# Hybrid attention block with differential heads and a squared-ReLU feed-forward

A Trainium2 kernel in Tile, and a series of changes to it. Each change is traced through the code, then its result is given.

The kernel runs over four token tiles of 512 columns and eight head groups, of which four are differential. The fp32 operands of the weight, score and value matmuls are split into a high and a low float32r part, and TensorE adds their products in PSUM. In a differential stage, VectorE reduces score chunks from two `ps` slots into `row` tiles with a running minimum, ScalarE exponentiates them, and `weigh` transposes blocks through three `pt` slots and applies the values. `finish` sums squares per head, `head_rms` turns them into row factors that pass through `r_scr` to `out_proj`, and a feed-forward with a squared ReLU follows. The framework derives the waits for data dependencies from the order in which accesses are traced; helpers such as `defer`, `tick` and the generators decide that order.

## The inputs

The reference program's inputs, by name, type and shape:

~~~text
x: float32 [1, 2048, 1024]
norm1_g: float32 [1, 1024]
w_in: float32 [1, 1024, 3072]
lambda_q1: float32 [1, 64]
lambda_k1: float32 [1, 64]
lambda_q2: float32 [1, 64]
lambda_k2: float32 [1, 64]
diff_subln_g: float32 [1, 128]
sb_norm_g: float32 [1, 64]
w_out: float32 [1, 1024, 1024]
norm2_g: float32 [1, 1024]
w_up: float32 [1, 1024, 4096]
w_down: float32 [1, 4096, 1024]
final_norm_g: float32 [1024]
~~~

## The kernel

This version passes the check below. Parts that the changes do not touch are left out, as marked.

~~~python
import math
from contextlib import ExitStack
import concourse.bass as bass
import concourse.tile as tile
from concourse import mybir
from concourse._compat import with_exitstack
from concourse.masks import make_identity
F32 = mybir.dt.float32
F32R = mybir.dt.float32r
I32 = mybir.dt.int32
BF16 = mybir.dt.bfloat16
AF = mybir.ActivationFunctionType
ALU = mybir.AluOpType
PSUM = bass.MemoryType.PSUM
DRAM = bass.MemoryType.DRAM
P = 128
S = 2048
D = 1024
DB = D // P
DFF = 4096
TW = 512
NT = S // TW
NG = 8
NDIFF = 4
NHEADS = 12
EPS = 1e-6
LAMBDA_INIT = 0.8 - 0.6 * math.exp(-0.0)
BIG = 1.0e30
ROOT_MAX = math.sqrt(3.4028234663852886e38 / 128)
LAM_MAX = 1.0e33
FW = 2
HW = 1024
TLS = False
WLOOK = 2
SLOOK = 2
WRB = 3
WPB = 2
XSG = 4
XSM = 2
XW = 2
XW2 = 2
XLD = 4
VD = 4
VDEF = 6
BAL = 1
CW = 512
CPT = 9
CPC = (1,)
MSQ = 1
T0T = True
HSD = 24
T0U = 2
HP = 50
OTB = 1
RW = "tile"
LAG = 3
ATB = 4
KB = 5
VB = 5
PSS = 2
PST = 3
PSO = 1
PSP = 2
ROWB = 5
TMPB = 6
LA_D = 1
LA_S = 3
MARG = 0.3
DEL_D = 0.6
DEL_S = 0.1
ALR = 0
MSD = 20
STD = 12
MXS = 5
MX0 = 6
TDR = 5
TDF = 12
NFO = 10.0
FW1 = 8
TSP = 2
T0M = 8
T0P = 8
HWT = 3
F0W = 6
P1S = 4
PPU = 2
def f32(ap):
    return ap.bitcast(F32)
@with_exitstack
def hybrid_block(ctx, tc, xT, n1g, w_in, lq1, lk1, lq2, lk2, subg, sbg, w_out, n2g, w_up, w_down, fg, outT):
    nc = tc.nc
    PE, V, A, G = nc.tensor, nc.vector, nc.scalar, nc.gpsimd
    const = ctx.enter_context(tc.tile_pool(name="const", bufs=1))
    dram = ctx.enter_context(tc.tile_pool(name="dram", bufs=1, space=DRAM))
    small = ctx.enter_context(tc.tile_pool(name="small", bufs=6))
    ident = const.tile([P, P], F32, name="ident")
    make_identity(nc, ident)
    identb = const.tile([P, P], BF16, name="identb")
    ones = const.tile([P, P], F32, name="ones")
    G.memset(ones, 1.0)
    sel = const.tile([P, 4], F32, name="sel")
# ... lines 102 to 105 left out
    selr = const.tile([P, 4], F32R, name="selr")
    V.tensor_copy(selr, sel)
    onesr = const.tile([P, P], F32R, name="onesr")
    V.tensor_copy(onesr, ones)
    def load_vec(src, name, shape):
        t = const.tile(shape, F32, name=name)
        nc.sync.dma_start(t, src)
        return t
    g1t = load_vec(n1g, "g1t", [P, DB])
    g2t = const.tile([P, DB], F32, name="g2t")
    gft = const.tile([P, DB], F32, name="gft")
    gain_d = const.tile([P, 1], F32, name="gain_d")
    gain_s = const.tile([P, 1], F32, name="gain_s")
    neg_lam = const.tile([P, 1], F32, name="neg_lam")
    lam_inv = const.tile([P, 1], F32, name="lam_inv")
    lam_row = const.tile([96, 1], F32, name="lam_row")
    def late_consts():
        nc.sync.dma_start(g2t, n2g)
        nc.sync.dma_start(gft, fg)
        nc.sync.dma_start(gain_d, subg)
        V.tensor_scalar(out=gain_d, in0=gain_d, scalar1=1.0 - LAMBDA_INIT, scalar2=None, op0=ALU.mult)
        nc.sync.dma_start(gain_s[0:64], sbg)
        nc.sync.dma_start(gain_s[64:128], sbg)
        le = const.tile([P, 2], F32, name="le")
        for n, (qv, kv_) in enumerate(((lq1, lk1), (lq2, lk2))):
            qt = small.tile([P, 64], F32, name="lqt", bufs=1)
            kt = small.tile([P, 64], F32, name="lkt", bufs=1)
            nc.sync.dma_start(qt, qv.to_broadcast([P, 64]))
            nc.sync.dma_start(kt, kv_.to_broadcast([P, 64]))
            V.tensor_mul(qt, qt, kt)
            V.reduce_sum(out=le[:, n:n + 1], in_=qt, axis=mybir.AxisListType.X)
        A.activation(out=le, in_=le, func=AF.Exp)
        V.tensor_tensor(out=neg_lam, in0=le[:, 1:2], in1=le[:, 0:1], op=ALU.subtract)
        V.tensor_scalar(out=neg_lam, in0=neg_lam, scalar1=-LAMBDA_INIT, scalar2=None, op0=ALU.add)
        V.tensor_scalar(out=neg_lam, in0=neg_lam, scalar1=LAM_MAX, scalar2=-LAM_MAX, op0=ALU.min, op1=ALU.max)
        V.scalar_tensor_tensor(out=lam_inv, in0=neg_lam, scalar=-1.0, in1=neg_lam, op0=ALU.mult, op1=ALU.max)
        V.tensor_scalar(out=lam_inv, in0=lam_inv, scalar1=1.0, scalar2=None, op0=ALU.max)
        V.reciprocal(out=lam_inv, in_=lam_inv)
        V.memset(lam_row, 1.0)
        V.tensor_copy(lam_row[0:8 * NDIFF], lam_inv[0:8 * NDIFF])
    k_scr = [[dram.tile([P, 1024], F32, name=f"ks{t}_{g}") for g in range(NG)] for t in range(NT - 1)]
    v_scr = [[dram.tile([P, 1024], F32, name=f"vs{t}_{g}") for g in range(NG)] for t in range(NT - 1)]
    o_scr = [[dram.tile([P, TW], F32, name=f"os{t}_{g}") for g in range(NG)] for t in range(NT)]
    ms_scr = [dram.tile([NHEADS, TW], F32, name=f"ms{t}") for t in range(NT)]
    l_scr = [[dram.tile([TW], F32, name=f"ls{t}_{g}") for g in range(NDIFF)] for t in range(NT)]
    r_scr = [dram.tile([NHEADS, TW], F32, name=f"rs{t}") for t in range(NT)]
    h_scr = [[dram.tile([P, TW], F32, name=f"hs{t}_{d}") for d in range(DB)] for t in range(NT)]
    wrp = ctx.enter_context(tc.tile_pool(name="wrp", bufs=WRB))
    wp = ctx.enter_context(tc.tile_pool(name="wp", bufs=WPB))
    xp = ctx.enter_context(tc.tile_pool(name="xp", bufs=1))
    bcp = ctx.enter_context(tc.tile_pool(name="bcp", bufs=1))
    tpa = ctx.enter_context(tc.tile_pool(name="tpa", bufs=TMPB))
    ps_p = ctx.enter_context(tc.tile_pool(name="ps_p", bufs=PSP, space=PSUM))
    sqs0 = bcp.tile([P, TW], F32, name="sqs0")
    rb2 = []
    ps_x = []
    def rsqrt(v, n, p=P, table=True):
        r = small.tile([P, 64], F32, name="rs_r", bufs=1)[:p, :n]
        t = small.tile([P, 64], F32, name="rs_t", bufs=1)[:p, :n]
        if table:
            A.activation(out=t, in_=v, func=AF.Sqrt)
            V.reciprocal(out=r, in_=t)
        else:
            V.tensor_scalar(out=t.bitcast(I32), in0=v.bitcast(I32), scalar1=1, scalar2=None, op0=ALU.logical_shift_right)
            V.tensor_scalar(out=r.bitcast(I32), in0=t.bitcast(I32), scalar1=-1, scalar2=0x5F3759DF, op0=ALU.mult, op1=ALU.add)
        for _ in range(1 if table else 3):
            V.tensor_tensor(out=t, in0=v, in1=r, op=ALU.mult)
            V.scalar_tensor_tensor(out=t, in0=t, scalar=-0.5, in1=r, op0=ALU.mult, op1=ALU.mult)
            V.scalar_tensor_tensor(out=r, in0=t, scalar=1.5, in1=r, op0=ALU.add, op1=ALU.mult)
        return r
    def rstd_rows(sq, out, pool, tag, table=True):
        nb = out.shape[-1] // P
        ps = pool.tile([P, TW], F32, tag=tag, name="ps_sum")
        for b in range(nb):
            PE.matmul(ps[:, b:b + 1], lhsT=sq[:, b * P:(b + 1) * P], rhs=ones[:, 0:1], start=True, stop=True)
        v = small.tile([P, nb], F32, name="rs_v")
        V.tensor_scalar(out=v, in0=ps[:, 0:nb], scalar1=1.0 / D, scalar2=EPS, op0=ALU.mult, op1=ALU.add)
        r = rsqrt(v, nb, table=table)
        rh = small.tile([P, nb], F32R, name="rs_h")
        rl = small.tile([P, nb], F32, name="rs_l")
        V.tensor_copy(rh, r)
        V.tensor_tensor(out=rl, in0=r, in1=f32(rh), op=ALU.subtract)
        dh = tpa.tile([P, TW], F32R, tag="tmp", name="dgh")
        dl = tpa.tile([P, TW], F32R, tag="tmp", name="dgl")
# ... lines 190 to 193 left out
        ps2 = pool.tile([P, TW], F32, tag=tag, name="ps_bc")
# ... lines 195 to 199 left out
    light = [A]
    def copy(out, in_):
        if light[0] is A:
            A.copy(out, in_)
        else:
            V.tensor_copy(out, in_)
    def subtract(out, in0, in1):
        (G if light[0] is A and not sub_v[0] else V).tensor_tensor(out=out, in0=in0, in1=in1, op=ALU.subtract)
    def load_w(src, pool, tag, parts=1):
        wr = wrp.tile([P, D], F32, tag="wr", name="wr")
        if len(src.shape) == 3:
            src = src.rearrange("p a c -> p (a c)")
        n = D // parts
        for c in range(0, D, n):
            nc.sync.dma_start(wr[:, c:c + n], src[:, c:c + n])
        return wr, pool, tag, n
    def split_w(wr, pool, tag, n):
        wh = pool.tile([P, D], F32R, tag=tag + "h", name=tag + "h")
        wl = pool.tile([P, D], F32R, tag=tag + "l", name=tag + "l")
        for c in range(0, D, n):
            copy(wh[:, c:c + n], wr[:, c:c + n])
            G.tensor_tensor(out=wl[:, c:c + n], in0=wr[:, c:c + n], in1=f32(wh[:, c:c + n]), op=ALU.subtract)
        return wh, wl
    def cols(g):
        return (4 + g, g, 8 + g) if g < NDIFF else (12 + g, 8 + g, 16 + g)
    w_srcs = [w_in[c] for _ in range(NT) for g in range(NG) for c in cols(g)]
    w_srcs += [w_out[d] for _ in range(NT) for d in range(DB)]
# ... lines 227 to 229 left out
    def fill_w():
        while len(w_raw) < WLOOK and w_next[0] < len(w_srcs):
            w_raw.append(load_w(w_srcs[w_next[0]], wp, "w"))
            w_next[0] += 1
        while len(w_got) < SLOOK and w_raw:
            w_got.append(split_w(*w_raw.pop(0)))
    def next_w():
        fill_w()
        return w_got.pop(0)
    def mm3(ps, w, cs, xh, xl, start, stop):
        wh, wl = w
        PE.matmul(ps, lhsT=wh[:, cs], rhs=xh, start=start, stop=False)
        PE.matmul(ps, lhsT=wh[:, cs], rhs=xl, start=False, stop=False)
        PE.matmul(ps, lhsT=wl[:, cs], rhs=xh, start=False, stop=stop)
    def blk(d):
        return slice(d * P, (d + 1) * P)
    later = []
    def defer(fn, steps):
        later.append([steps, fn])
    def tick():
        for it in list(later):
            it[0] -= 1
            if it[0] <= 0:
                later.remove(it)
                it[1]()
    def flush():
        while later:
            later.pop(0)[1]()
    def run_later(gen, steps):
        def go():
            if next(gen, 0) != 0:
                defer(go, steps)
        defer(go, steps)
    def out_proj(T, mixed, sqs):
        for g in range(NG):
            rb = tpa.tile([P, TW], F32, tag="tmp", name="rb")
            if g < NDIFF:
                nc.sync.dma_start(rb, r_scr[T][g:g + 1, :].to_broadcast([P, TW]))
            else:
# ... lines 269 to 271 left out
            ot = tpa.tile([P, TW], F32, tag="tmp", name="om")
# ... lines 273 to 282 left out
        for d in range(DB):
            w = next_w()
            xr = tpa.tile([P, TW], F32, tag="tmp", name="xr")
            nc.sync.dma_start(xr, xT[blk(d), T * TW:(T + 1) * TW])
            ps = ps_p.tile([P, TW], F32, tag="pp", name="ps_h")
# ... lines 288 to 294 left out
            else:
                sq = tpa.tile([P, TW], F32, tag="tmp", name="sq")
                A.activation(out=sq, in_=xr, func=AF.Square)
                V.tensor_tensor(out=sqs, in0=sqs, in1=sq, op=ALU.add)
        run_later(rstd_rows(sqs, rb2[T], ps_x[0], "px"), STD)
    def head_stats(T):
        v = small.tile([96, 64], F32, name="msv", bufs=1)
        l = small.tile([96, 64], F32, name="msl", bufs=1)
        G.memset(l, 1.0)
        nc.sync.dma_start(v, ms_scr[T].rearrange("h (b t) -> (h b) t", t=64))
        for g in range(NDIFF):
            nc.sync.dma_start(l[8 * g:8 * g + 8], l_scr[T][g].rearrange("(b t) -> b t", t=64))
        defer(lambda: head_rms(T, v, l), HSD)
    def head_rms(T, v, l):
        q = small.tile([96, 64], F32, name="msq", bufs=1)
        fits = small.tile([96, 64], F32, name="msf", bufs=1)
        V.tensor_scalar(out=l, in0=l, scalar1=lam_row[:, 0:1], scalar2=None, op0=ALU.mult)
        V.tensor_scalar(out=fits, in0=l, scalar1=ROOT_MAX, scalar2=1.8e19, op0=ALU.mult, op1=ALU.min)
        V.tensor_tensor(out=fits, in0=fits, in1=fits, op=ALU.mult)
        V.tensor_tensor(out=fits, in0=v, in1=fits, op=ALU.is_le)
        V.tensor_tensor(out=q, in0=l, in1=l, op=ALU.mult)
        V.scalar_tensor_tensor(out=v, in0=q, scalar=EPS, in1=v, op0=ALU.mult, op1=ALU.add)
        r = rsqrt(v, 64, 96, table=False)
        V.scalar_tensor_tensor(out=r, in0=r, scalar=lam_row[:, 0:1], in1=fits, op0=ALU.mult, op1=ALU.mult)
        nc.sync.dma_start(r_scr[T].rearrange("h (b t) -> (h b) t", t=64), r)
    def xtiles(n):
        return (xp.tile([P, TW], F32R, tag=f"xh{n}", name=f"xh{n}"),
                xp.tile([P, TW], F32R, tag=f"xl{n}", name=f"xl{n}"))
    with ExitStack() as pa:
        acon = pa.enter_context(tc.tile_pool(name="acon", bufs=1))
        qp = pa.enter_context(tc.tile_pool(name="qp", bufs=2))
        kp = pa.enter_context(tc.tile_pool(name="kp", bufs=KB))
        vp = pa.enter_context(tc.tile_pool(name="vp", bufs=VB))
        rowp = pa.enter_context(tc.tile_pool(name="rowp", bufs=ROWB))
        atp = pa.enter_context(tc.tile_pool(name="atp", bufs=ATB))
        ap_ = pa.enter_context(tc.tile_pool(name="ap", bufs=2))
        ps_s = pa.enter_context(tc.tile_pool(name="ps_s", bufs=PSS, space=PSUM))
        ps_t = pa.enter_context(tc.tile_pool(name="ps_t", bufs=PST, space=PSUM))
        ps_o = pa.enter_context(tc.tile_pool(name="ps_o", bufs=PSO, space=PSUM))
        base = acon.tile([P, S], F32, name="base")
        maskb = acon.tile([P, P], BF16, name="maskb")
        G.iota(base, pattern=[[-1, S]], base=S - P, channel_multiplier=1, allow_small_or_imprecise_dtypes=True)
        def attention_consts():
            V.tensor_copy(identb, ident)
            A.activation(out=base, in_=base, func=AF.Abs)
            G.memset(base[0:64, S - 64:S], BIG)
            G.memset(maskb, 0.0)
            G.affine_select(out=maskb, in_=maskb, compare_op=ALU.is_gt, fill=-BIG, base=0, pattern=[[-1, P]],
                            channel_multiplier=1)
        rbx, xs = {}, {}
        q2t, qlt, kt, vt = {}, {}, {}, {}
        def x_stats(T, tiles=None):
            rbx[T] = ap_.tile([P, TW], F32, tag="rbx", name="rbx")
            sqs = sqs0
            raws = []
            def load(d):
                raws.append(tpa.tile([P, TW], F32, tag="tmp", name="xraw"))
                nc.sync.dma_start(raws[d], xT[blk(d), T * TW:(T + 1) * TW])
# ... lines 353 to 355 left out
            for d in range(DB):
# ... lines 357 to 359 left out
                sq = sqs if d == 0 else tpa.tile([P, TW], F32, tag="tmp", name="sq")
                if tiles is not None and d % 2 == 0:
                    G.tensor_tensor(out=sq, in0=raw, in1=raw, op=ALU.mult)
                else:
                    A.activation(out=sq, in_=raw, func=AF.Square)
                if d > 0:
                    V.tensor_tensor(out=sqs, in0=sqs, in1=sq, op=ALU.add)
                yield
            if tiles is None:
                for _ in range(XW):
                    yield
            for _ in rstd_rows(sqs, rbx[T], ps_t, "pt", T == 0 and T0T):
                for _ in range(1 if tiles is not None else XW2):
                    yield
        first_stats = []
        next_x = []
        v_left = {}
        def load_x(T):
            if T == 0:
                rows = [rowp.tile([P, 2064], F32, tag="row", name="xrow") for _ in range(2)]
                raws = {d: rows[d // 4][:, (d % 4) * TW:(d % 4 + 1) * TW] for d in range(DB)}
                stats = x_stats(0, raws)
                for d in range(DB):
                    nc.sync.dma_start(raws[d], xT[blk(d), 0:TW])
                    split_x(d, raws[d])
                    next(stats)
                first_stats.append(stats)
                return
            raws = []
            for d in range(DB + XLD):
                if d < DB:
                    raws.append(tpa.tile([P, TW], F32, tag="tmp", name="xraw"))
                    nc.sync.dma_start(raws[d], xT[blk(d), T * TW:(T + 1) * TW])
                if d >= XLD:
                    split_x(d - XLD, raws[d - XLD])
                yield
        def split_x(d, raw):
            h, lo = xs[d] = xtiles(d)
            A.activation(out=h, in_=raw, func=AF.Copy, scale=g1t[:, d:d + 1])
            V.scalar_tensor_tensor(out=lo, in0=raw, scalar=g1t[:, d:d + 1], in1=f32(h), op0=ALU.mult, op1=ALU.subtract)
        def project(T, g):
            diff = g < NDIFF
            if g == 0:
# ... lines 403 to 407 left out
                else:
                    for _ in next_x.pop():
                        pass
            stats = x_stats(T + 1) if g == XSG and T + 1 < NT else None
            late = None
            kk = kp.tile([P, 1024], F32R, tag="k", name="k")
            vv = vp.tile([P, 1024], F32R, tag="v", name="v")
            kt[T, g, T], vt[T, g, T] = kk, vv
            for t in (range(T) if diff else range(T - 1, -1, -1)):
                for tt, pool, scr, nm in ((kt, kp, k_scr, "k"), (vt, vp, v_scr, "v")):
                    k2 = pool.tile([P, 1024], F32R, tag=nm, name=nm)
                    nc.sync.dma_start(f32(k2), scr[t][g])
                    tt[T, g, t] = k2
            q2 = qp.tile([P, 2, TW], F32R, tag="q2", name="q2")
            ql = qp.tile([P, TW], F32R, tag="ql", name="ql")
            q2t[T, g], qlt[T, g] = q2, ql
            def evacuate(n, ps):
                tmp = scaled(T, ps, 1.0 if n != 1 else -0.125 * 4.0 ** (g + 1) if diff else 0.125)
                halves = ((slice(0, 64), slice(64, 128)), (slice(64, 128), slice(0, 64)))
                if n == 0:
                    for m, (hf, ot) in enumerate(halves):
                        ms_ = slice(m * TW, (m + 1) * TW)
                        copy(kk[hf, ms_], tmp[hf])
                        subtract(kk[ot, ms_], tmp[hf], f32(kk[hf, ms_]))
                    if T < NT - 1:
                        nc.sync.dma_start(k_scr[T][g], f32(kk))
                elif n == 1:
                    for m, (hf, ot) in enumerate(halves):
                        copy(q2[hf, m, :], tmp[hf])
                        subtract(ql[hf, :], tmp[hf], f32(q2[hf, m, :]))
                        V.tensor_copy(q2[ot, m, :], f32(q2[hf, m, :]))
                else:
                    v_left[T, g] = lambda: transpose_v(T, g, vv, tmp)
                    defer(lambda: values_of(T, g), VDEF)
            for n in range(3):
                w = next_w()
                if T == 0 and g == 0 and n == 1:
                    attention_consts()
                    late_consts()
                ps = ps_p.tile([P, TW], F32, tag="pp", name="ps_proj")
                for d in range(DB):
                    mm3(ps, w, blk(d), xs[d][0], xs[d][1], d == 0, d == DB - 1)
                    yield
                    if stats is not None and d % XSM == XSM - 1:
                        if next(stats, 0) == 0:
                            stats = None
# ... lines 454 to 471 left out
        def values_of(T, g):
            fn = v_left.pop((T, g), None)
            if fn is not None:
                fn()
        def scaled(T, ps, by):
            tmp = tpa.tile([P, TW], F32, tag="tmp", name="pj")
            if by == 1.0:
                V.tensor_tensor(out=tmp, in0=ps, in1=rbx[T], op=ALU.mult)
            else:
                V.scalar_tensor_tensor(out=tmp, in0=ps, scalar=by, in1=rbx[T], op0=ALU.mult, op1=ALU.mult)
            return tmp
        def transpose_v(T, g, vv, vf):
            pt = ps_t.tile([P, TW], F32, tag="pt", name="ps_vt")
            for b in range(TW // P):
                PE.transpose(pt[:, blk(b)], vf[:, blk(b)], ident)
            if g < NDIFF:
                v4 = vv.rearrange("p (b s c) -> p b s c", s=2, c=P)
                hi, lo = v4[:, :, 0, :], v4[:, :, 1, :]
                src = pt.rearrange("p (b c) -> p b c", c=P)
            else:
                v4 = vv.rearrange("p (b s c) -> p b s c", s=4, c=64)
                hi, lo = v4[:, :, 0::3, :], v4[:, :, 1:3, :]
                src = pt.rearrange("p (b s c) -> p b s c", s=2, c=64)
            A.copy(hi, src)
            V.tensor_tensor(out=lo, in0=src, in1=f32(hi), op=ALU.subtract)
            if T < NT - 1:
                nc.sync.dma_start(v_scr[T][g], f32(vv))
        def scores(T, g, m, qb, c, n, diag):
            kv = kt[T, g, c]
            q2, ql = q2t[T, g], qlt[T, g]
            ps = ps_s.tile([P, TW], F32, tag="ps", name="ps_sc")
            r = slice(64 * m, 64 * m + 64)
            PE.matmul(ps[:, :n], lhsT=q2[:, m, blk(qb)], rhs=kv[:, m * TW:m * TW + n], start=True, stop=False)
            PE.matmul(ps[:, :n], lhsT=ql[r, blk(qb)], rhs=kv[r, m * TW:m * TW + n], start=False, stop=not diag)
            if diag:
                PE.matmul(ps[:, n - P:n], lhsT=identb, rhs=maskb, start=False, stop=True)
            return ps
        todo = []
        MSP = {0: (ps_p, "pp"), 1: (ps_t, "pt"), 2: (ps_s, "ps"), 3: (ps_o, "po")}[MSQ]
        def weigh(T, g, po, kbs, getter, diff, m, last_kb, first, last, done):
            values_of(T, g)
            for n0 in range(0, len(kbs), 2):
                part = kbs[n0:n0 + 2]
                pt = ps_t.tile([P, TW], F32, tag="pt", name="ps_at")
                spans, o = [], 0
                for kb in part:
                    qqs = (1,) if kb == last_kb else (0, 1)
                    spans.append((kb, o, qqs))
                    for qq in qqs:
                        PE.transpose(pt[:, o:o + P], getter(qq, kb), ident)
                        o += P
                ah = atp.tile([P, TW], F32R, tag="ah", name="ah")
                al = atp.tile([P, TW], F32R, tag="al", name="al")
                A.copy(ah[:, :o], pt[:, :o])
                if diff and ALR and (n0 // 2) % ALR == 0:
                    A.copy(f32(al[:, :o]), pt[:, :o])
                    G.tensor_tensor(out=al[:, :o], in0=f32(al[:, :o]), in1=f32(ah[:, :o]), op=ALU.subtract)
                else:
                    V.tensor_tensor(out=al[:, :o], in0=pt[:, :o], in1=f32(ah[:, :o]), op=ALU.subtract)
                def apply(spans=spans, ah=ah, al=al, n0=n0, part=part):
                    if first and n0 == 0:
                        po["po"] = next_po()
                    for kb, so, qqs in spans:
                        w = len(qqs) * P
                        dst = po["po"][:, qqs[0] * P:2 * P]
                        vv = vt[T, g, kb // 4][:, (kb % 4) * 256:(kb % 4 + 1) * 256]
                        st = first and n0 == 0 and kb == part[0]
                        sp = last and n0 + 2 >= len(kbs) and kb == part[-1]
                        if diff:
                            PE.matmul(dst, lhsT=vv[:, 0:P], rhs=ah[:, so:so + w], start=st, stop=False)
                            PE.matmul(dst, lhsT=vv[:, 0:P], rhs=al[:, so:so + w], start=False, stop=False)
                            PE.matmul(dst, lhsT=vv[:, P:2 * P], rhs=ah[:, so:so + w], start=False, stop=sp)
                        else:
                            PE.matmul(dst, lhsT=vv[:, blk(m)], rhs=ah[:, so:so + w], start=st, stop=False)
                            PE.matmul(dst, lhsT=vv[:, blk(m)], rhs=al[:, so:so + w], start=False, stop=sp)
                if n0 + 2 < len(kbs):
                    todo.append(apply)
                else:
                    todo.append(lambda: (apply(), done()))
                yield
                if len(todo) > LAG:
                    todo.pop(0)()
                    yield
        def finish(T, g, j, ot):
            tok = j * 256
            nc.sync.dma_start(o_scr[T][g][:, tok:tok + 256], ot)
            sq = ap_.tile([P, 256], F32, tag="osq", name="osq", bufs=1)
            sh = ap_.tile([P, 256], F32R, tag="osh", name="osh", bufs=1)
            sl = ap_.tile([P, 256], F32R, tag="osl", name="osl", bufs=1)
            A.activation(out=sq, in_=ot, func=AF.Square, scale=lam_inv if g < NDIFF else 1.0)
            A.copy(sh, sq)
            V.tensor_tensor(out=sl, in0=sq, in1=f32(sh), op=ALU.subtract)
            s2, h0, nh = (selr[:, 0:2], g, 1) if g < NDIFF else (selr[:, 2:4], 4 + 2 * (g - 4), 2)
            def sums():
                ps = MSP[0].tile([P, TW], F32, tag=MSP[1], name="ps_ms")
                PE.matmul(ps[0:2, 0:256], lhsT=s2, rhs=sh, start=True, stop=False)
                PE.matmul(ps[0:2, 0:256], lhsT=s2, rhs=sl, start=False, stop=True)
                ms = ap_.tile([P, 256], F32, tag="ms", name="ms", bufs=1)
                V.tensor_copy(ms[0:nh], ps[0:nh, 0:256])
                nc.sync.dma_start(ms_scr[T][h0:h0 + nh, tok:tok + 256], ms[0:nh])
                if g == NG - 1 and j == 1:
                    head_stats(T)
            defer(sums, MSD)
        def next_po():
            return ps_o.tile([P, 2 * P], F32, tag="po", name="po")
        def diff_stages(T, g):
            slope = 2.0 ** (-2 * (g + 1))
            lsum = []
            def stage(j):
                atts = []
                def scores_of():
                    if j == 0:
                        lsum.append(small.tile([P, TW // P], F32, tag="lsum", name="lsum", bufs=2))
                    for qq in range(2):
                        qb = 2 * j + qq
                        i = 4 * T + qb
                        t1 = P * (i + 1)
                        mn = small.tile([P, 2, NT], F32, tag="mn", name="mn")
                        l = small.tile([P, 1], F32, tag="l", name="l")
                        rows = []
                        order = [T] + list(range(T))
                        for m in range(2):
                            row = rowp.tile([P, 2064], F32, tag="row", name="row")
                            rows.append(row)
                            for n_, c in enumerate(order):
                                n = min(TW, t1 - c * TW)
                                ps = scores(T, g, m, qb, c, n, False)
                                b0 = c * TW - P * i + S - P
                                with tc.high_priority(offset=HP):
                                  V.tensor_tensor_reduce(
                                    out=row[:, c * TW:c * TW + n], in0=ps[:, :n], in1=base[:, b0:b0 + n], scale=slope,
                                    scalar=3.0e38 if n_ == 0 else mn[:, m, n_ - 1:n_], op0=ALU.add, op1=ALU.min,
                                    accum_out=mn[:, m, n_:n_ + 1])
                                yield
                            A.activation(out=row[:, :t1], in_=row[:, :t1], func=AF.Exp, scale=-1.0,
                                         bias=mn[:, m, T:T + 1], accum_out=l if m else lsum[0][:, qb:qb + 1])
                        r = small.tile([P, 1], F32, tag="r", name="r")
                        V.reciprocal(out=r, in_=l)
                        c2 = small.tile([P, 1], F32, tag="c2", name="c2")
                        V.scalar_tensor_tensor(out=c2, in0=lsum[0][:, qb:qb + 1], scalar=neg_lam, in1=r,
                                               op0=ALU.mult, op1=ALU.mult)
                        for c in range(0, t1, CW):
                            cs = slice(c, min(t1, c + CW))
                            if T >= CPT and (c // CW) in CPC:
                                A.activation(out=rows[1][:, cs], in_=rows[1][:, cs], func=AF.Copy, scale=c2)
                                G.tensor_tensor(out=rows[0][:, cs], in0=rows[0][:, cs], in1=rows[1][:, cs], op=ALU.add)
                                continue
                            V.scalar_tensor_tensor(out=rows[0][:, cs], in0=rows[1][:, cs], scalar=c2, in1=rows[0][:, cs],
                                                   op0=ALU.mult, op1=ALU.add)
                        atts.append(rows[0])
                    if j == 1:
                        nc.sync.dma_start(l_scr[T][g].rearrange("(b p) -> p b", p=P), lsum[0])
                def weigh_of():
                    last_kb = 4 * T + 2 * j + 1
                    mine = {}
                    def done():
                        ot = ap_.tile([P, 2 * P], F32, tag="ot", name="ot")
                        A.copy(ot, mine["po"])
                        finish(T, g, j, ot)
                    yield from weigh(T, g, mine, list(range(last_kb + 1)), lambda qq, kb: atts[qq][:, blk(kb)],
                                     True, 0, last_kb, True, True, done)
# ... lines 633 to 635 left out
        def sb_stages(T, g):
            out = []
            state = {}
            def stage(j, m, c):
                last_kb = 4 * T + 2 * j + 1
                mine = {}
                def scores_of():
                    row = rowp.tile([P, 2064], F32, tag="row", name="row")
# ... lines 644 to 663 left out
                def weigh_of():
                    tv = mine["tv"]
                    hi_kb = last_kb if c == T else 4 * c + 3
                    def done():
                        if c > 0:
                            return
                        if m == 0:
                            state["ot"] = ap_.tile([P, 2 * P], F32, tag="ot", name="ot")
                        po, ot = state[j, m, "po"]["po"], state["ot"]
                        tmp = ap_.tile([P, 2 * P], F32, tag="otmp", name="otmp", bufs=OTB)
# ... lines 674 to 720 left out
        NF = 27.0
# ... lines 722 to 760 left out
    with ExitStack() as pb:
        hp = pb.enter_context(tc.tile_pool(name="hp", bufs=1, reuse_waits=RW))
        rb2 += [hp.tile([P, TW], F32, name=f"rb2_{t}") for t in range(NT)]
        NH = S // HW
        NTH = HW // TW
        NCH = DFF // (FW * P)
        ps_d = pb.enter_context(tc.tile_pool(name="ps_d", bufs=4, space=PSUM))
        ps_x.append(pb.enter_context(tc.tile_pool(name="ps_x", bufs=2, space=PSUM)))
        def hp_tiles(n):
            return (hp.tile([P, TW], F32R, tag=f"hh{n}", name=f"hh{n}"),
                    hp.tile([P, TW], F32R, tag=f"hl{n}", name=f"hl{n}"))
        def prep(H, t, out):
            for d in range(DB):
                raw = tpa.tile([P, TW], F32, tag="tmp", name="hraw")
                nc.sync.dma_start(raw, h_scr[H * NTH + t][d])
                h, lo = (hp_tiles if t == 0 else xtiles)(d)
                A.activation(out=h, in_=raw, func=AF.Copy, scale=g2t[:, d:d + 1])
                V.scalar_tensor_tensor(out=lo, in0=raw, scalar=g2t[:, d:d + 1], in1=f32(h), op0=ALU.mult, op1=ALU.subtract)
                out[t, d] = h, lo
                yield
        hs = {}
        with ExitStack() as pm:
            mp = pm.enter_context(tc.tile_pool(name="mp", bufs=1, reuse_waits=RW))
            def mtiles(g):
                return (mp.tile([P, TW], F32R, tag=f"mh{g}", name="mh"),
                        mp.tile([P, TW], F32R, tag=f"ml{g}", name="ml"))
            gens = [rest] + [out_proj(T, mtiles if T % 2 else xtiles, mp.tile([P, TW], F32, tag="sqs", name="sqs", bufs=2)) for T in range(1, NT)]
# ... lines 788 to 798 left out
        bp = pb.enter_context(tc.tile_pool(name="bp", bufs=2, reuse_waits=RW))
        accs = {}
        def load_acc(H, t, d):
            accs[H, t, d] = hp.tile([P, TW], F32, tag=f"acc{t}_{d}", name="acc")
            nc.sync.dma_start(accs[H, t, d], h_scr[H * NTH + t][d])
        def final(H, t, c0=0, n=TW, wait=3):
            T = H * NTH + t
# ... lines 806 to 808 left out
            def on_pool(d):
                return H + 1 == NH and (d in (2, 4, 6) if end else d % 2 == 0 if last else d % T0M < T0P)
            sqs = bp.tile([P, TW], F32, tag="fs", name="sqs")
            for d in range(DB):
# ... lines 813 to 815 left out
                else:
                    sq = tpa.tile([P, TW], F32, tag="tmp", name="sq")
# ... lines 818 to 822 left out
            rb3 = bp.tile([P, TW], F32, tag="rb3", name="rb3", bufs=3)
# ... lines 824 to 828 left out
            for d in range(DB):
                a = accs[H, t, d][:, cs]
                if last:
                    if d % 2 == 0:
                        pair = bp.tile([P, 2, n], F32, tag="uh" if end else "ul", name="fo", bufs=6)
# ... lines 834 to 848 left out
        def chain(*gens):
            for g in gens:
                yield from g
        def down_w(c):
            return [split_w(*load_w(w_down[blk(c * FW + f), :], bp, "d")) for f in range(FW)]
        def up(H, us, by_tile):
# ... lines 855 to 861 left out
            for f, t in order:
# ... lines 863 to 865 left out
                ps = ps_p.tile([P, TW], F32, tag="pp", name="ps_u")
# ... lines 867 to 869 left out
                u = tpa.tile([P, TW], F32, tag="tmp", name="u")
                V.scalar_tensor_tensor(out=u, in0=ps, scalar=0.0, in1=rb2[H * NTH + t], op0=ALU.max, op1=ALU.mult)
                G.tensor_tensor(out=u, in0=u, in1=u, op=ALU.mult)
                uh = bp.tile([P, TW], F32R, tag="uh", name="uh", bufs=6)
                ul = bp.tile([P, TW], F32R, tag="ul", name="ul", bufs=6)
# ... lines 875 to 878 left out
        def down(H, ws, us, parts=(1,) * NTH):
            for t in range(NTH):
                n = TW // parts[t]
                for cs in (slice(c, c + n) for c in range(0, TW, n)):
                    for d in range(DB):
                        ps = ps_d.tile([P, TW], F32, tag="pd", name="ps_d")
                        for f in range(FW):
                            mm3(ps[:, cs], ws[f], blk(d), us[t, f][0][:, cs], us[t, f][1][:, cs], f == 0, f == FW - 1)
                        a = accs[H, t, d][:, cs]
                        V.tensor_tensor(out=a, in0=ps[:, cs], in1=a, op=ALU.add)
                        yield
# ... lines 890 to 935 left out
def kernel(x, norm1_g, w_in, lambda_q1, lambda_k1, lambda_q2, lambda_k2, diff_subln_g, sb_norm_g, w_out,
# ... lines 937 to 940 left out
    def c(a):
        return np.ascontiguousarray(a)
    def blocks(w):
        return c(w.reshape(DB, P, -1, P).transpose(2, 1, 0, 3))
# ... lines 945 to 961 left out
    args = [nc.dram_tensor(f"in_{n}", a.shape, mybir.dt.from_np(a.dtype), kind="ExternalInput").ap() for n, a in ins.items()]
    args.append(nc.dram_tensor("outT", (D, S), F32, kind="ExternalOutput").ap())
# ... lines 964 to 968 left out
~~~

## The check

Each version is built for the chip and then run in the instruction-level simulator with its race detector on. The run must end, and the outputs must be finite and agree with the reference within bounds. A version can fail by a data race (a PSUM bank conflict among them), a semaphore race, a deadlock, NaN or inf, wrong values, a read of memory that it has not written, or a refusal by the build. The simulator fills memory that was never written with NaN and refuses most reads of bytes that still belong to an earlier tile. Tile gives a tile its slot at its first write; tiles of one tag take their slots in the order in which the code first writes them, while other ready work may be reordered; a deadlock over slots is found when the kernel is built.

## Change 1, to the kernel above

~~~diff
--- before.py
+++ after.py
@@ -26,7 +26,7 @@
 EPS = 1e-6
 LAMBDA_INIT = 0.8 - 0.6 * math.exp(-0.0)
 BIG = 1.0e30
-ROOT_MAX = math.sqrt(3.4028234663852886e38 / 128)
+HUGE = 2.6e36
 LAM_MAX = 1.0e33
 FW = 2
 HW = 1024
@@ -50,7 +50,7 @@
 T0T = True
 HSD = 24
 T0U = 2
-HP = 50
+HP = 100
 OTB = 1
 RW = "tile"
 LAG = 3
@@ -117,6 +117,7 @@
     gain_d = const.tile([P, 1], F32, name="gain_d")
     gain_s = const.tile([P, 1], F32, name="gain_s")
     neg_lam = const.tile([P, 1], F32, name="neg_lam")
+    lam_big = const.tile([P, 1], F32, name="lam_big")
     lam_inv = const.tile([P, 1], F32, name="lam_inv")
     lam_row = const.tile([96, 1], F32, name="lam_row")
     def late_consts():
@@ -137,12 +138,14 @@
         A.activation(out=le, in_=le, func=AF.Exp)
         V.tensor_tensor(out=neg_lam, in0=le[:, 1:2], in1=le[:, 0:1], op=ALU.subtract)
         V.tensor_scalar(out=neg_lam, in0=neg_lam, scalar1=-LAMBDA_INIT, scalar2=None, op0=ALU.add)
+        V.tensor_tensor(out=le[:, 0:1], in0=neg_lam, in1=neg_lam, op=ALU.subtract)
         V.tensor_scalar(out=neg_lam, in0=neg_lam, scalar1=LAM_MAX, scalar2=-LAM_MAX, op0=ALU.min, op1=ALU.max)
-        V.scalar_tensor_tensor(out=lam_inv, in0=neg_lam, scalar=-1.0, in1=neg_lam, op0=ALU.mult, op1=ALU.max)
-        V.tensor_scalar(out=lam_inv, in0=lam_inv, scalar1=1.0, scalar2=None, op0=ALU.max)
-        V.reciprocal(out=lam_inv, in_=lam_inv)
+        V.scalar_tensor_tensor(out=lam_big, in0=neg_lam, scalar=-1.0, in1=neg_lam, op0=ALU.mult, op1=ALU.max)
+        V.tensor_scalar(out=lam_big, in0=lam_big, scalar1=1.0, scalar2=None, op0=ALU.max)
+        V.tensor_tensor(out=neg_lam, in0=neg_lam, in1=le[:, 0:1], op=ALU.add)
+        V.reciprocal(out=lam_inv, in_=lam_big)
         V.memset(lam_row, 1.0)
-        V.tensor_copy(lam_row[0:8 * NDIFF], lam_inv[0:8 * NDIFF])
+        V.tensor_copy(lam_row[0:8 * NDIFF], lam_big[0:8 * NDIFF])
     k_scr = [[dram.tile([P, 1024], F32, name=f"ks{t}_{g}") for g in range(NG)] for t in range(NT - 1)]
     v_scr = [[dram.tile([P, 1024], F32, name=f"vs{t}_{g}") for g in range(NG)] for t in range(NT - 1)]
     o_scr = [[dram.tile([P, TW], F32, name=f"os{t}_{g}") for g in range(NG)] for t in range(NT)]
@@ -307,15 +310,12 @@
         defer(lambda: head_rms(T, v, l), HSD)
     def head_rms(T, v, l):
         q = small.tile([96, 64], F32, name="msq", bufs=1)
-        fits = small.tile([96, 64], F32, name="msf", bufs=1)
-        V.tensor_scalar(out=l, in0=l, scalar1=lam_row[:, 0:1], scalar2=None, op0=ALU.mult)
-        V.tensor_scalar(out=fits, in0=l, scalar1=ROOT_MAX, scalar2=1.8e19, op0=ALU.mult, op1=ALU.min)
-        V.tensor_tensor(out=fits, in0=fits, in1=fits, op=ALU.mult)
-        V.tensor_tensor(out=fits, in0=v, in1=fits, op=ALU.is_le)
-        V.tensor_tensor(out=q, in0=l, in1=l, op=ALU.mult)
-        V.scalar_tensor_tensor(out=v, in0=q, scalar=EPS, in1=v, op0=ALU.mult, op1=ALU.add)
-        r = rsqrt(v, 64, 96, table=False)
-        V.scalar_tensor_tensor(out=r, in0=r, scalar=lam_row[:, 0:1], in1=fits, op0=ALU.mult, op1=ALU.mult)
+        V.reciprocal(out=l, in_=l)
+        V.scalar_tensor_tensor(out=q, in0=l, scalar=lam_row[:, 0:1], in1=v, op0=ALU.mult, op1=ALU.mult)
+        V.scalar_tensor_tensor(out=q, in0=l, scalar=lam_row[:, 0:1], in1=q, op0=ALU.mult, op1=ALU.mult)
+        V.tensor_scalar(out=q, in0=q, scalar1=EPS, scalar2=None, op0=ALU.add)
+        r = rsqrt(q, 64, 96, table=False)
+        V.tensor_tensor(out=r, in0=r, in1=l, op=ALU.mult)
         nc.sync.dma_start(r_scr[T].rearrange("h (b t) -> (h b) t", t=64), r)
     def xtiles(n):
         return (xp.tile([P, TW], F32R, tag=f"xh{n}", name=f"xh{n}"),
~~~

The change keeps `lam_big` beside its reciprocal, copies it into `lam_row`, rewrites `head_rms` to scale by the reciprocal of `l` without the `fits` mask, and doubles `HP`. Two things are to be checked: whether the new `q` and `r` in `head_rms` equal the old normalisation and stay finite, and whether the `row` and `ps` slots can still be granted with the reduce at the larger offset.

`finish` squares `ot` with `scale=lam_inv` for differential groups, so with B for `lam_big` and M for the unscaled sum, `v` is M/B². The old lines took the inverse root of M/B² + EPS·l²/B² and multiplied it by 1/B. The two new products form (B/l)²·M/B² = M/l²; adding `EPS`, taking the inverse root and multiplying by 1/l gives 1/sqrt(M + EPS·l²), the same value. `l` sums `Exp` terms taken against the row minimum, so one term is 1 and at most 2048 add up. Hence 1/l is finite and `q` is at least `EPS`. The old `fits` mask cleared entries with M/l² above about 2.7e36 or M/B² above about 3.2e38; below both, dropping it changes nothing and `q` stays finite. The self-difference of a finite `neg_lam` adds 0.

`HP` changes only which ready instruction goes first. The 2 `ps` and 5 `row` slots go out in code order within a tag, so running one ready instruction never takes another's slot. What can eventually run is the same at 50 and 100, and the kernel builds at 50. In `head_rms`, `l` is now held to the last product; the old `rsqrt(v, ...)` held `v` through its third step, and the operations after that take no slot.

Verdict: it passes the check.

Result: the version passed the check.

## Change 2, on top of change 1

~~~diff
--- before.py
+++ after.py
@@ -163,16 +163,19 @@
     rb2 = []
     ps_x = []
     def rsqrt(v, n, p=P, table=True):
+        c = small.tile([P, 64], F32, name="rs_c", bufs=1)[:p, :n]
         r = small.tile([P, 64], F32, name="rs_r", bufs=1)[:p, :n]
         t = small.tile([P, 64], F32, name="rs_t", bufs=1)[:p, :n]
+        V.tensor_scalar(out=c, in0=v, scalar1=HUGE, scalar2=None, op0=ALU.min)
         if table:
-            A.activation(out=t, in_=v, func=AF.Sqrt)
+            A.activation(out=t, in_=c, func=AF.Sqrt)
             V.reciprocal(out=r, in_=t)
         else:
-            V.tensor_scalar(out=t.bitcast(I32), in0=v.bitcast(I32), scalar1=1, scalar2=None, op0=ALU.logical_shift_right)
+            V.tensor_scalar(out=t.bitcast(I32), in0=c.bitcast(I32), scalar1=1, scalar2=None, op0=ALU.logical_shift_right)
             V.tensor_scalar(out=r.bitcast(I32), in0=t.bitcast(I32), scalar1=-1, scalar2=0x5F3759DF, op0=ALU.mult, op1=ALU.add)
+        V.scalar_tensor_tensor(out=r, in0=v, scalar=HUGE, in1=r, op0=ALU.is_le, op1=ALU.mult)
         for _ in range(1 if table else 3):
-            V.tensor_tensor(out=t, in0=v, in1=r, op=ALU.mult)
+            V.tensor_tensor(out=t, in0=c, in1=r, op=ALU.mult)
             V.scalar_tensor_tensor(out=t, in0=t, scalar=-0.5, in1=r, op0=ALU.mult, op1=ALU.mult)
             V.scalar_tensor_tensor(out=r, in0=t, scalar=1.5, in1=r, op0=ALU.add, op1=ALU.mult)
         return r
~~~

The change makes `rsqrt` work on a copy `c` of its input clamped at `HUGE`, and multiplies the first estimate by the comparison of `v` with `HUGE`. Two things are to be checked: whether the Newton steps on `c` and the masked `r` give the inverse root for every `v` that the callers pass, and whether the single `rs_c` slot is free again before each later call writes it.

`c` is the smaller of `v` and `HUGE`, and the new product multiplies the estimate by 1 where `v` is at most 2.6e36 and by 0 above. `rstd_rows` and `head_rms` both pass a non-negative quantity plus `EPS`, so neither the `Sqrt` nor the reciprocal meets zero. Up to the limit `c` equals `v`, and each step computes r·(1.5 − 0.5·v·r²). Above it, where `table` is false, the estimate from `c` is finite, about 6.2e-19, and the mask makes it 0; then `t` is 0 and `r` is 1.5·0. The true inverse root there is below 6.3e-19, so 0 stands for it without an infinity or NaN.

The `rs_c` tile is written by the minimum and read by `Sqrt` or the shift, then by the first line of each of the 1 or 3 steps. `rs_t`, also with one slot, is first written after `c` and last read after the last read of `c`. The hold on `c` therefore ends inside the hold on `t`, and freeing either needs nothing from a later call. The later minimum gets its slot.

Verdict: it passes the check.

Result: the version passed the check.

## Change 3, on top of change 2

~~~diff
--- before.py
+++ after.py
@@ -50,7 +50,11 @@
 T0T = True
 HSD = 24
 T0U = 2
-HP = 100
+PH = "B"
+PO = 50
+ALD = 1
+OSD = 4
+QD = 2
 OTB = 1
 RW = "tile"
 LAG = 3
@@ -68,7 +72,6 @@
 MARG = 0.3
 DEL_D = 0.6
 DEL_S = 0.1
-ALR = 0
 MSD = 20
 STD = 12
 MXS = 5
@@ -220,6 +223,9 @@
             nc.sync.dma_start(wr[:, c:c + n], src[:, c:c + n])
         return wr, pool, tag, n
     def split_w(wr, pool, tag, n):
+        with shift("f"):
+            return split_w_(wr, pool, tag, n)
+    def split_w_(wr, pool, tag, n):
         wh = pool.tile([P, D], F32R, tag=tag + "h", name=tag + "h")
         wl = pool.tile([P, D], F32R, tag=tag + "l", name=tag + "l")
         for c in range(0, D, n):
@@ -249,6 +255,16 @@
         PE.matmul(ps, lhsT=wl[:, cs], rhs=xh, start=False, stop=stop)
     def blk(d):
         return slice(d * P, (d + 1) * P)
+    class shift:
+        def __init__(self, k):
+            self.k = k if k in PH else ""
+        def __enter__(self):
+            self.d = PO if self.k.islower() else -PO
+            if self.k:
+                tc.cur_priority += self.d
+        def __exit__(self, *a):
+            if self.k:
+                tc.cur_priority -= self.d
     later = []
     def defer(fn, steps):
         later.append([steps, fn])
@@ -258,6 +274,13 @@
             if it[0] <= 0:
                 later.remove(it)
                 it[1]()
+    def once(fn, steps):
+        left = [fn]
+        def go():
+            if left:
+                left.pop()()
+        defer(go, steps)
+        return go
     def flush():
         while later:
             later.pop(0)[1]()
@@ -376,7 +399,7 @@
                     yield
         first_stats = []
         next_x = []
-        v_left = {}
+        v_left, q_left = {}, {}
         def load_x(T):
             if T == 0:
                 rows = [rowp.tile([P, 2064], F32, tag="row", name="xrow") for _ in range(2)]
@@ -438,7 +461,8 @@
                     for m, (hf, ot) in enumerate(halves):
                         copy(q2[hf, m, :], tmp[hf])
                         subtract(ql[hf, :], tmp[hf], f32(q2[hf, m, :]))
-                        V.tensor_copy(q2[ot, m, :], f32(q2[hf, m, :]))
+                    q_left[T, g] = once(lambda: [V.tensor_copy(q2[ot, m, :], f32(q2[hf, m, :]))
+                                                 for m, (hf, ot) in enumerate(halves)], QD)
                 else:
                     v_left[T, g] = lambda: transpose_v(T, g, vv, tmp)
                     defer(lambda: values_of(T, g), VDEF)
@@ -500,6 +524,7 @@
             if T < NT - 1:
                 nc.sync.dma_start(v_scr[T][g], f32(vv))
         def scores(T, g, m, qb, c, n, diag):
+            q_left[T, g]()
             kv = kt[T, g, c]
             q2, ql = q2t[T, g], qlt[T, g]
             ps = ps_s.tile([P, TW], F32, tag="ps", name="ps_sc")
@@ -526,12 +551,10 @@
                 ah = atp.tile([P, TW], F32R, tag="ah", name="ah")
                 al = atp.tile([P, TW], F32R, tag="al", name="al")
                 A.copy(ah[:, :o], pt[:, :o])
-                if diff and ALR and (n0 // 2) % ALR == 0:
-                    A.copy(f32(al[:, :o]), pt[:, :o])
-                    G.tensor_tensor(out=al[:, :o], in0=f32(al[:, :o]), in1=f32(ah[:, :o]), op=ALU.subtract)
-                else:
-                    V.tensor_tensor(out=al[:, :o], in0=pt[:, :o], in1=f32(ah[:, :o]), op=ALU.subtract)
-                def apply(spans=spans, ah=ah, al=al, n0=n0, part=part):
+                low = once(lambda pt=pt, ah=ah, al=al, o=o: V.tensor_tensor(
+                    out=al[:, :o], in0=pt[:, :o], in1=f32(ah[:, :o]), op=ALU.subtract), ALD)
+                def apply(spans=spans, ah=ah, al=al, n0=n0, part=part, low=low):
+                    low()
                     if first and n0 == 0:
                         po["po"] = next_po()
                     for kb, so, qqs in spans:
@@ -556,6 +579,9 @@
                     todo.pop(0)()
                     yield
         def finish(T, g, j, ot):
+            with shift("d"):
+                finish_(T, g, j, ot)
+        def finish_(T, g, j, ot):
             tok = j * 256
             nc.sync.dma_start(o_scr[T][g][:, tok:tok + 256], ot)
             sq = ap_.tile([P, 256], F32, tag="osq", name="osq", bufs=1)
@@ -563,9 +589,10 @@
             sl = ap_.tile([P, 256], F32R, tag="osl", name="osl", bufs=1)
             A.activation(out=sq, in_=ot, func=AF.Square, scale=lam_inv if g < NDIFF else 1.0)
             A.copy(sh, sq)
-            V.tensor_tensor(out=sl, in0=sq, in1=f32(sh), op=ALU.subtract)
+            low = once(lambda: V.tensor_tensor(out=sl, in0=sq, in1=f32(sh), op=ALU.subtract), OSD)
             s2, h0, nh = (selr[:, 0:2], g, 1) if g < NDIFF else (selr[:, 2:4], 4 + 2 * (g - 4), 2)
             def sums():
+                low()
                 ps = MSP[0].tile([P, TW], F32, tag=MSP[1], name="ps_ms")
                 PE.matmul(ps[0:2, 0:256], lhsT=s2, rhs=sh, start=True, stop=False)
                 PE.matmul(ps[0:2, 0:256], lhsT=s2, rhs=sl, start=False, stop=True)
@@ -600,13 +627,12 @@
                                 n = min(TW, t1 - c * TW)
                                 ps = scores(T, g, m, qb, c, n, False)
                                 b0 = c * TW - P * i + S - P
-                                with tc.high_priority(offset=HP):
-                                  V.tensor_tensor_reduce(
+                                with shift("B"): V.tensor_tensor_reduce(
                                     out=row[:, c * TW:c * TW + n], in0=ps[:, :n], in1=base[:, b0:b0 + n], scale=slope,
                                     scalar=3.0e38 if n_ == 0 else mn[:, m, n_ - 1:n_], op0=ALU.add, op1=ALU.min,
                                     accum_out=mn[:, m, n_:n_ + 1])
                                 yield
-                            A.activation(out=row[:, :t1], in_=row[:, :t1], func=AF.Exp, scale=-1.0,
+                            with shift("C"): A.activation(out=row[:, :t1], in_=row[:, :t1], func=AF.Exp, scale=-1.0,
                                          bias=mn[:, m, T:T + 1], accum_out=l if m else lsum[0][:, qb:qb + 1])
                         r = small.tile([P, 1], F32, tag="r", name="r")
                         V.reciprocal(out=r, in_=l)
~~~

The change replaces `high_priority` by a `shift` class that edits `tc.cur_priority`, and defers the `q2` copies and the `al` and `sl` subtractions through `once`. Two things are to be checked: whether each deferred write is issued before the matmuls that read `q2`, `al` and `sl`, and whether the slots of `pt` and the single-buffered `osq`, `osh` and `osl` can be granted with those later accesses.

`once` keeps its function in `left` and pops it, so the function runs once, at its tick or at the first direct call. `scores` calls `q_left[T, g]()` ahead of its first matmul, `apply` calls `low()` ahead of the matmuls on `al`, and `sums` calls `low()` ahead of those on `sl`. Each write is traced before its readers and gets a dependency. The defaults `pt=pt, ah=ah, al=al, o=o` fix the loop values, and the `q2` copies fill the other 64 partitions of both `m`.

The deferred subtraction still needs only `pt`, `ah` and an `al` slot, and the one in `finish_` only `sq`, `sh` and the `sl` slot. All `al` delays are 1 and all `sl` delays 4, and `tick` and `todo` go first in, first out, so the tag order stays. No slot wait and no operand is added to the version it starts from; `ALR` was 0, so its branch never ran. `shift` acts only for "B", by 50 and back. With slots granted in tag order, a priority cannot take a slot from another tile, so no circle forms.

Verdict: it passes the check.

Result: the version passed the check.

## Change 4, to the kernel above

~~~diff
--- before.py
+++ after.py
@@ -117,6 +117,7 @@
     gain_d = const.tile([P, 1], F32, name="gain_d")
     gain_s = const.tile([P, 1], F32, name="gain_s")
     neg_lam = const.tile([P, 1], F32, name="neg_lam")
+    lam_big = const.tile([P, 1], F32, name="lam_big")
     lam_inv = const.tile([P, 1], F32, name="lam_inv")
     lam_row = const.tile([96, 1], F32, name="lam_row")
     def late_consts():
@@ -137,12 +138,14 @@
         A.activation(out=le, in_=le, func=AF.Exp)
         V.tensor_tensor(out=neg_lam, in0=le[:, 1:2], in1=le[:, 0:1], op=ALU.subtract)
         V.tensor_scalar(out=neg_lam, in0=neg_lam, scalar1=-LAMBDA_INIT, scalar2=None, op0=ALU.add)
+        V.tensor_tensor(out=le[:, 0:1], in0=neg_lam, in1=neg_lam, op=ALU.subtract)
         V.tensor_scalar(out=neg_lam, in0=neg_lam, scalar1=LAM_MAX, scalar2=-LAM_MAX, op0=ALU.min, op1=ALU.max)
-        V.scalar_tensor_tensor(out=lam_inv, in0=neg_lam, scalar=-1.0, in1=neg_lam, op0=ALU.mult, op1=ALU.max)
-        V.tensor_scalar(out=lam_inv, in0=lam_inv, scalar1=1.0, scalar2=None, op0=ALU.max)
-        V.reciprocal(out=lam_inv, in_=lam_inv)
+        V.scalar_tensor_tensor(out=lam_big, in0=neg_lam, scalar=-1.0, in1=neg_lam, op0=ALU.mult, op1=ALU.max)
+        V.tensor_scalar(out=lam_big, in0=lam_big, scalar1=1.0, scalar2=None, op0=ALU.max)
+        V.tensor_tensor(out=neg_lam, in0=neg_lam, in1=le[:, 0:1], op=ALU.add)
+        V.reciprocal(out=lam_inv, in_=lam_big)
         V.memset(lam_row, 1.0)
-        V.tensor_copy(lam_row[0:8 * NDIFF], lam_inv[0:8 * NDIFF])
+        V.tensor_copy(lam_row[0:8 * NDIFF], lam_big[0:8 * NDIFF])
     k_scr = [[dram.tile([P, 1024], F32, name=f"ks{t}_{g}") for g in range(NG)] for t in range(NT - 1)]
     v_scr = [[dram.tile([P, 1024], F32, name=f"vs{t}_{g}") for g in range(NG)] for t in range(NT - 1)]
     o_scr = [[dram.tile([P, TW], F32, name=f"os{t}_{g}") for g in range(NG)] for t in range(NT)]
~~~

The change adds `lam_big`, adds the difference of `neg_lam` with itself back after the clamp, and fills the differential rows of `lam_row` from `lam_big` instead of `lam_inv`. Two things are to be checked: whether `lam_row` holds the factor by which the unchanged `head_rms` multiplies `l` and `r`, and whether reusing `le[:, 0:1]` leaves `neg_lam` with its intended value.

`finish` squares `ot` with `scale=lam_inv`, and `lam_inv` is 1/B, where B is `lam_big`, the larger of |`neg_lam`| and 1. With M for the unscaled sum, `v` is M/B². The unchanged `head_rms` multiplies `l` by `lam_row`, adds EPS·l² to `v`, and multiplies the inverse root by `lam_row` again. With 1/B in `lam_row` this gives 1/sqrt(M + EPS·l²). With B it gives B/sqrt(M/B² + EPS·B²·l²), which is B²/sqrt(M + EPS·B⁴·l²).

Where the `EPS` term is small, the factor is B² times the right one: 2.25 times for |`neg_lam`| = 1.5. Nothing bounds `neg_lam` by 1, since `le` is the `Exp` of sums of 64 products. `fits` stays 1, because its bound did not shrink.

`le[:, 0:1]` was last needed by the subtraction that forms `neg_lam`. Its new content is `neg_lam` minus itself, 0 for a finite value, so `neg_lam` keeps its clamped value and this place holds. The wrong factors are rows 0 to 31 of `r`; `out_proj` broadcasts them through `r_scr` for `g < NDIFF`, and the four differential groups reach the output mis-scaled.

Verdict: it gives wrong values.

Result: the version gave wrong values.

~~~text
output 0 (1, 2048, 1024): relative error 1.149e-01 (under 2e-2 is asked for); farthest at (0, 710, 593): -0.4177468419075012 for -2.046959638595581
~~~

## Change 5, on top of change 2

~~~diff
--- before.py
+++ after.py
@@ -50,7 +50,11 @@
 T0T = True
 HSD = 24
 T0U = 2
-HP = 100
+PH = "B"
+PO = 50
+ALD = 1
+OSD = 4
+QD = 2
 OTB = 1
 RW = "tile"
 LAG = 3
@@ -68,7 +72,6 @@
 MARG = 0.3
 DEL_D = 0.6
 DEL_S = 0.1
-ALR = 0
 MSD = 20
 STD = 12
 MXS = 5
@@ -249,6 +252,16 @@
         PE.matmul(ps, lhsT=wl[:, cs], rhs=xh, start=False, stop=stop)
     def blk(d):
         return slice(d * P, (d + 1) * P)
+    class shift:
+        def __init__(self, k):
+            self.k = k if k in PH else ""
+        def __enter__(self):
+            self.d = PO if self.k.islower() else -PO
+            if self.k:
+                tc.cur_priority += self.d
+        def __exit__(self, *a):
+            if self.k:
+                tc.cur_priority -= self.d
     later = []
     def defer(fn, steps):
         later.append([steps, fn])
@@ -258,6 +271,13 @@
             if it[0] <= 0:
                 later.remove(it)
                 it[1]()
+    def once(fn, steps):
+        left = [fn]
+        def go():
+            if left:
+                left.pop()()
+        defer(go, steps)
+        return go
     def flush():
         while later:
             later.pop(0)[1]()
@@ -376,7 +396,7 @@
                     yield
         first_stats = []
         next_x = []
-        v_left = {}
+        v_left, q_left = {}, {}
         def load_x(T):
             if T == 0:
                 rows = [rowp.tile([P, 2064], F32, tag="row", name="xrow") for _ in range(2)]
@@ -425,6 +445,9 @@
             ql = qp.tile([P, TW], F32R, tag="ql", name="ql")
             q2t[T, g], qlt[T, g] = q2, ql
             def evacuate(n, ps):
+                with shift("A"):
+                    evacuate_(n, ps)
+            def evacuate_(n, ps):
                 tmp = scaled(T, ps, 1.0 if n != 1 else -0.125 * 4.0 ** (g + 1) if diff else 0.125)
                 halves = ((slice(0, 64), slice(64, 128)), (slice(64, 128), slice(0, 64)))
                 if n == 0:
@@ -438,7 +461,8 @@
                     for m, (hf, ot) in enumerate(halves):
                         copy(q2[hf, m, :], tmp[hf])
                         subtract(ql[hf, :], tmp[hf], f32(q2[hf, m, :]))
-                        V.tensor_copy(q2[ot, m, :], f32(q2[hf, m, :]))
+                    q_left[T, g] = once(lambda: [V.tensor_copy(q2[ot, m, :], f32(q2[hf, m, :]))
+                                                 for m, (hf, ot) in enumerate(halves)], QD)
                 else:
                     v_left[T, g] = lambda: transpose_v(T, g, vv, tmp)
                     defer(lambda: values_of(T, g), VDEF)
@@ -500,6 +524,7 @@
             if T < NT - 1:
                 nc.sync.dma_start(v_scr[T][g], f32(vv))
         def scores(T, g, m, qb, c, n, diag):
+            q_left[T, g]()
             kv = kt[T, g, c]
             q2, ql = q2t[T, g], qlt[T, g]
             ps = ps_s.tile([P, TW], F32, tag="ps", name="ps_sc")
@@ -526,12 +551,10 @@
                 ah = atp.tile([P, TW], F32R, tag="ah", name="ah")
                 al = atp.tile([P, TW], F32R, tag="al", name="al")
                 A.copy(ah[:, :o], pt[:, :o])
-                if diff and ALR and (n0 // 2) % ALR == 0:
-                    A.copy(f32(al[:, :o]), pt[:, :o])
-                    G.tensor_tensor(out=al[:, :o], in0=f32(al[:, :o]), in1=f32(ah[:, :o]), op=ALU.subtract)
-                else:
-                    V.tensor_tensor(out=al[:, :o], in0=pt[:, :o], in1=f32(ah[:, :o]), op=ALU.subtract)
-                def apply(spans=spans, ah=ah, al=al, n0=n0, part=part):
+                low = once(lambda pt=pt, ah=ah, al=al, o=o: V.tensor_tensor(
+                    out=al[:, :o], in0=pt[:, :o], in1=f32(ah[:, :o]), op=ALU.subtract), ALD)
+                def apply(spans=spans, ah=ah, al=al, n0=n0, part=part, low=low):
+                    low()
                     if first and n0 == 0:
                         po["po"] = next_po()
                     for kb, so, qqs in spans:
@@ -556,6 +579,9 @@
                     todo.pop(0)()
                     yield
         def finish(T, g, j, ot):
+            with shift("d"):
+                finish_(T, g, j, ot)
+        def finish_(T, g, j, ot):
             tok = j * 256
             nc.sync.dma_start(o_scr[T][g][:, tok:tok + 256], ot)
             sq = ap_.tile([P, 256], F32, tag="osq", name="osq", bufs=1)
@@ -563,9 +589,10 @@
             sl = ap_.tile([P, 256], F32R, tag="osl", name="osl", bufs=1)
             A.activation(out=sq, in_=ot, func=AF.Square, scale=lam_inv if g < NDIFF else 1.0)
             A.copy(sh, sq)
-            V.tensor_tensor(out=sl, in0=sq, in1=f32(sh), op=ALU.subtract)
+            low = once(lambda: V.tensor_tensor(out=sl, in0=sq, in1=f32(sh), op=ALU.subtract), OSD)
             s2, h0, nh = (selr[:, 0:2], g, 1) if g < NDIFF else (selr[:, 2:4], 4 + 2 * (g - 4), 2)
             def sums():
+                low()
                 ps = MSP[0].tile([P, TW], F32, tag=MSP[1], name="ps_ms")
                 PE.matmul(ps[0:2, 0:256], lhsT=s2, rhs=sh, start=True, stop=False)
                 PE.matmul(ps[0:2, 0:256], lhsT=s2, rhs=sl, start=False, stop=True)
@@ -600,13 +627,12 @@
                                 n = min(TW, t1 - c * TW)
                                 ps = scores(T, g, m, qb, c, n, False)
                                 b0 = c * TW - P * i + S - P
-                                with tc.high_priority(offset=HP):
-                                  V.tensor_tensor_reduce(
+                                with shift("B"): V.tensor_tensor_reduce(
                                     out=row[:, c * TW:c * TW + n], in0=ps[:, :n], in1=base[:, b0:b0 + n], scale=slope,
                                     scalar=3.0e38 if n_ == 0 else mn[:, m, n_ - 1:n_], op0=ALU.add, op1=ALU.min,
                                     accum_out=mn[:, m, n_:n_ + 1])
                                 yield
-                            A.activation(out=row[:, :t1], in_=row[:, :t1], func=AF.Exp, scale=-1.0,
+                            with shift("C"): A.activation(out=row[:, :t1], in_=row[:, :t1], func=AF.Exp, scale=-1.0,
                                          bias=mn[:, m, T:T + 1], accum_out=l if m else lsum[0][:, qb:qb + 1])
                         r = small.tile([P, 1], F32, tag="r", name="r")
                         V.reciprocal(out=r, in_=l)
~~~

The change adds a `shift` class over `tc.cur_priority`, wraps `evacuate`, `finish`, the score reduce and the `Exp` in it, and defers the `q2`, `al` and `sl` writes through `once`. Two things are to be checked: whether `q_left[T, g]` and each `low` run before the matmuls that need them, and whether `pt` and `ps` slots can be granted under the resulting priorities and delays.

In `project`, the second `evacuate` writes one 64-partition half of `q2` per `m` and stores the other two copies in `q_left[T, g]`. The matmuls that read `q2` are in `scores`, whose first line calls that function; `go` pops it, so a later tick does nothing. `apply` begins with `low()` before any matmul on `al`, and `sums` begins with `low()` before the matmuls on `sl`. Every write is therefore traced ahead of its readers, with `pt`, `ah`, `al` and `o` bound as defaults.

`PH` is "B", so the wrappers "A", "d" and "C" change nothing and the score reduce alone moves by 50. It reads one of 2 `ps` slots, and the `q2` copies traced before `ps` is first written need no slot of their own. A `pt` tile, one of 3, is freed by `A.copy` and by `low`, which needs an `al` slot; `LAG` leaves at most 3 applies pending when `weigh` takes its next block, and `ATB` is 4. Equal delays keep the `al` order and the `sl` order, and each operand is the one in the version it starts from. Slots follow tag order, so priority cannot withhold one, and all are granted.

Verdict: it passes the check.

Result: the version passed the check.
